# A change to a kernel

A Trainium2 kernel in Tile. Each change is traced through the code before it is run; then its result is given, and at the end why.

## The inputs

From the reference program:

~~~python
D_MODEL = 1024
BATCH = 1
SEQ = 512
DEPTH = 2
CHUNK = 64
N_META = 16
N_HEADS_A = 8
HEAD_DIM = 64
D_A = N_HEADS_A * HEAD_DIM
N_IDX_HEADS = 8
IDX_DIM = HEAD_DIM
TOPK_MAX = 256
POOL_WINDOWS = (2, 4, 8, 16)
N_POOL_GROUPS = len(POOL_WINDOWS)
D_B = D_MODEL // 2
POOL_GROUP_DIM = D_B // N_POOL_GROUPS
Q_BLOCK = 128
ROPE_THETA = 10000.0
EPS = 1e-6
NEG_INF = -1e30
IN_WIDTHS = (D_A, HEAD_DIM, HEAD_DIM, D_A, D_B, D_B, N_IDX_HEADS * IDX_DIM, IDX_DIM, N_IDX_HEADS, 2 * D_MODEL)
D_IN = sum(IN_WIDTHS)
kernel_name = 'hybrid_dsa_pool_gated_block'
_drawn_inputs = setup_inputs
def setup_inputs(seed: int = 0) -> dict:
    key = jax.random.key(seed)
    ks = jax.random.split(key, 12)
    def nrm(k, shape, scale):
        return scale * jax.random.normal(k, shape, jnp.float32)
    return {
        'x': nrm(ks[0], (BATCH, SEQ, D_MODEL), 1.0),
        'meta_tokens': nrm(ks[1], (N_META, D_MODEL), 1.0),
        'norm_gain': 1.0 + nrm(ks[2], (DEPTH, D_MODEL), 0.05),
        'w_in': nrm(ks[3], (DEPTH, D_MODEL, D_IN), D_MODEL ** -0.5),
        'q_norm_gain': 1.0 + nrm(ks[4], (DEPTH, HEAD_DIM), 0.05),
        'k_norm_gain': 1.0 + nrm(ks[5], (DEPTH, HEAD_DIM), 0.05),
        'pool_w': nrm(ks[6], (DEPTH, N_POOL_GROUPS, POOL_GROUP_DIM, POOL_GROUP_DIM), POOL_GROUP_DIM ** -0.5),
        'pool_b': nrm(ks[7], (DEPTH, D_B), 0.02),
        'pool_scale': 1.0 + nrm(ks[8], (DEPTH, D_B), 0.1),
        'w_branch_a': nrm(ks[9], (DEPTH, D_A, D_MODEL), D_A ** -0.5),
        'w_branch_b': nrm(ks[10], (DEPTH, D_B, D_MODEL), D_B ** -0.5),
        'w_out': nrm(ks[11], (DEPTH, D_MODEL, D_MODEL), D_MODEL ** -0.5),
    }
def setup_inputs(seed=0):
    import zlib
    import numpy as np
    out = dict(_drawn_inputs(seed))
    spreads = {}
    factors = {'q_norm_gain': 8.0, 'k_norm_gain': 8.0, 'pool_b': 6.016}
    for name, (base, spread) in spreads.items():
        noise = np.random.default_rng([zlib.crc32(name.encode()), seed]).standard_normal(out[name].shape)
        drawn = base * np.exp(spread * noise) if base else spread * noise
        out[name] = jnp.asarray(drawn.astype(out[name].dtype))
    for name, factor in factors.items():
        out[name] = (out[name] * factor).astype(out[name].dtype)
    return out
~~~

## The kernel

This version passes the check below. Parts that the changes do not touch are left out, as marked.

~~~python
from collections import deque
from contextlib import ExitStack, nullcontext
import concourse.bass as bass
import concourse.tile as tile
from concourse import mybir
from concourse._compat import with_exitstack
F32 = mybir.dt.float32
F32R = mybir.dt.float32r
AF = mybir.ActivationFunctionType
OP = mybir.AluOpType
AX = mybir.AxisListType
D = 1024
KT = D // 128
T = 528
NM = 16
# ... lines 16 to 27 left out
FULL = 1.05
CAP = 1.8
# ... lines 30 to 33 left out
LAG1 = 2
LAG2 = 3
LAG3 = 3
FI = 6
QN = 2
R_IDX = 3
UF = 2
QI = 3
LEAD = 5
NK = [144, 272, 400, 528]
KPARTS = [[(0, 144)], [(0, 272)], [(0, 400)], [(0, 272), (272, 256)]]
KV = 200
class Metered:
    def __init__(self, engine, cost):
        self.engine, self.cost, self.us = engine, cost, 0.0
    def __getattr__(self, name):
        fn = getattr(self.engine, name)
        def call(*a, **k):
            self.us += self.cost(name, *a)
            return fn(*a, **k)
        return call
def cols(ap):
# ... lines 56 to 59 left out
def pe_cost(name, out, a, b):
    if name == "transpose":
        return 0.082 if a.dtype == F32R else 0.107
    n = cols(b)
# ... lines 64 to 66 left out
def dve_cost(name, out, a=None, *rest):
    if name == "memset":
        return 0.08
    n = max(cols(out), cols(a))
    each = 0.00052 if name in ("tensor_copy", "tensor_scalar") else 0.00104
    return {"match_replace": 0.13, "tensor_tensor_reduce": 0.18}.get(name, 0.07) + n * each
@with_exitstack
def tile_block(ctx: ExitStack, tc: tile.TileContext, x, meta, w_in, pool_w, w_a, w_b, w_out, rows, hgain, c_tab, out):
# ... lines 75 to 77 left out
    one = ctx.enter_context(tc.tile_pool(name="one", bufs=1))
    wpool = ctx.enter_context(tc.tile_pool(name="wpool", bufs=2))
    tmp = ctx.enter_context(tc.tile_pool(name="tmp", bufs=2))
    psum = ctx.enter_context(tc.tile_pool(name="psum", bufs=4, space=bass.MemoryType.PSUM))
    ctx.enter_context(tc.manual_schedule(engines={mybir.EngineType.PE, mybir.EngineType.DVE}))
    def f(ap):
        return ap.bitcast(F32)
    BANKS = {"d": 3, "a": 4, "v": 1}
    def bank(tag, dt=F32):
        return psum.tile([128, 512], dt, tag=tag, name=tag, bufs=BANKS[tag])
# ... lines 88 to 97 stand in the diff
        mb = [3784, 4040, 4296, 4552]
        order = [2432, 1664, 1920, 1408, 1152, 0, 256]
        chunks += [[(wi[:, :, c:c + 256], 0)] for c in order]
        chunks += [[(w_rows(w_b[l], c, 512), 0)] for c in (0, 512)]
        by_dma |= set(range(len(chunks) - 8, len(chunks)))
        mixed |= set(range(len(chunks), len(chunks) + 10))
        chunks += [[(wi[:, :, c:c + 256], 0)] for c in (640, 896, *mb, 2760, 3016, 3272, 3528)]
        chunks += [[(w_rows(w_a[l], c, 512), 0)] for c in (0, 512)]
        chunks += [[(w_rows(w_out[l], c, 256), 0)] for c in (0, 256, 512, 768)]
    by_dma |= {len(chunks) - 4, len(chunks) - 3}
    kept_chunk = len(chunks) - 3
    mixed |= {len(chunks) - 2, len(chunks) - 1}
    W = {"load": 0, "prep": 0, "use": 0}
    raws, ready = {}, {}
    def w_place():
        c = W["load"]
        W["load"] += 1
        kt = chunks[c][0][0].shape[1]
        shape = [128, 2, 4, 128] if c in mixed else [128, kt // 2, 2048 // kt]
        raws[c] = [wpool.tile(shape, F32, tag="raw", name="raw", bufs=4) for s in range(2)]
        return c
    def w_fetch(c, s):
        kt = chunks[c][0][0].shape[1]
        if c in mixed:
            src = chunks[c][0][0]
            for eh in range(2):
                nc.sync.dma_start(raws[c][s][:, eh], src[:, 4 * s:4 * s + 4, eh * 128:eh * 128 + 128])
            return
        for src, o in chunks[c]:
            nc.sync.dma_start(raws[c][s][:, :, o:o + src.shape[2]], src[:, s * kt // 2:(s + 1) * kt // 2, :])
    def w_load():
        if W["load"] < len(chunks):
            c = w_place()
            for s in range(2):
                w_fetch(c, s)
    prep_q = deque()
# ... lines 134 to 136 left out
    def prep_one():
        popped[0] += 1
        prep_q.popleft()()
    def w_tile():
        return wpool.tile([128, 1024], F32R, tag="w", name="w", bufs=8)
    def w_prep_enqueue(casts_first=False, after=None):
        c = W["prep"]
        if c >= len(chunks):
            return
        W["prep"] += 1
        kt = chunks[c][0][0].shape[1]
        cols = 2048 // kt
        if c in plain:
            return
        ready[c] = {}
# ... lines 152 to 157 stand in the diff
                if which not in own:
                    own[which] = one.tile([128, KT, 256], F32R, tag=("Ahi", "Alo")[which], name="wo")
                i = len(parts[which])
                t = own[which][:, i:i + kt // 2, :]
            else:
                t = w_tile().rearrange("p (k e) -> p k e", e=cols)
            parts[which].extend(t[:, k] for k in range(kt // 2))
            return t
        his, own = {}, {}
        def high(s):
            his[s] = split(0)
            act.copy(his[s], raws[c][s])
        def low(s):
            dve.tensor_sub(split(1), raws[c][s], f(his[s]))
            if s == 1:
                del raws[c]
                w_load()
        def second():
            low(0)
            high(1)
        def minus(s):
            t = split(1)
            act.activation(t, raws[c][s], AF.Copy, scale=-1.0)
            gp.dma_start(t, raws[c][s], accum_op=OP.add)
        def plus(s):
            t = split(0)
            act.copy(t, raws[c][s])
            if s == 1:
                del raws[c]
                w_load()
                with tc.issue_after(added[0]):
                    first_sum(c + 1)
        def highs():
            with tc.issue_after(after) if after else nullcontext():
                high(0)
                high(1)
        if casts_first:
            prep_q.extend((highs, lambda: low(0), lambda: low(1)))
        elif c in by_dma:
            prep_q.extend((lambda: minus(0), lambda: minus(1), lambda: plus(0)))
            if c in metas:
                prep_q.append(lambda: meta_queries(metas[c], raws[c]))
# ... lines 200 to 205 stand in the diff
    def first_sum(c):
        if c in mixed:
            gp.dma_start(raws[c][0][:, 1], raws[c][0][:, 0], accum_op=OP.add)
    def mixed_prep(c):
        r0, r1 = raws[c]
        blk = {"a11": r0[:, 0], "a21": r0[:, 1], "a12": r1[:, 0], "a22": r1[:, 1]}
        src = {"a11": "a11", "a12": "a12", "a22": "a22", "s3": "a21", "s2": "s2", "s1": "a11", "s4": "a12"}
        ops = ready[c]
        soon = c <= len(chunks) - 2
        def hi(n):
            t = w_tile().rearrange("p (s k e) -> p s k e", s=2, k=4)
            ops[n] = t
            with marked():
                act.copy(t[:, 0], blk[src[n]])
        def lo(n):
            dve.tensor_sub(ops[n][:, 1], blk[src[n]], f(ops[n][:, 0]))
        def i0():
            hi("a12")
            if soon:
                hi("a11")
        def i1():
# ... lines 227 to 230 left out
            gp.dma_start(blk["a12"], blk["s2"], accum_op=OP.add)
            (lo if soon else hi)("a11")
# ... lines 233 to 236 left out
        def i3():
            hi("s2")
        def i4():
            lo("s2")
            hi("s1")
        def i5():
            lo("s1")
            hi("s3")
        def i6():
            lo("s3")
            hi("s4")
            first_sum(c + 1)
        def i7():
            lo("s4")
            hi("a22")
        def i8():
            lo("a22")
            del raws[c]
            w_load()
        def counted(fn):
            def item():
                fn()
# ... lines 259 to 261 left out
        return [counted(fn) for fn in (i0, i1, i2, i3, i4, i5, i6, i7, i8)]
    def flush_prep():
        while prep_q:
            prep_one()
    def chunk(ahead=True):
        flush_prep()
        c = W["use"]
        W["use"] += 1
        if ahead:
            w_prep_enqueue()
        return ready.pop(c)
    pend = deque()
    fill = deque()
    count = [0]
    rate = [1]
    def later(fn, n=2):
        pend.append((count[0] + n, fn))
    def pump(n=1):
        for _ in range(n):
            while fill:
                try:
                    next(fill[0])
                    break
                except StopIteration:
                    fill.popleft()
    credit = [0.0]
    sel = deque()
    spare, seen, share = [0.0], [0.0, 0.0], [FULL]
    def half_done():
        credit[0] += rate[0] / 2
        n = int(credit[0])
        credit[0] -= n
        pump(n)
    def group_done():
        count[0] += 1
        due = [p for p in pend if p[0] <= count[0]]
        for p in due:
            pend.remove(p)
        for p in due:
            p[1]()
        half_done()
        if prep_q and hold[0]:
            hold[0] -= 1
            prep_one()
        spare[0] += share[0] * (pe.us - seen[0]) - (dve.us - seen[1])
        spare[0] = min(spare[0], CAP)
        seen[0], seen[1] = pe.us, dve.us
        while spare[0] > 0 and sel:
            before = dve.us
            try:
                next(sel[0])
            except StopIteration:
                sel.popleft()
            spare[0] -= dve.us - before
        seen[1] = dve.us
# ... lines 317 to 319 left out
    def drain():
        while fill:
# ... lines 322 to 324 left out
    start = one.tile([128, 2, D], F32, tag="D", name="start")
    junk, mt = start[:, 0, :], start[:16, 1, :]
    dma = nc.sync.dma_start
    xt = one.tile([128, 4, D], F32, tag="C", name="xt")
# ... lines 329 to 340 left out
    def spin(n):
        ps = bank("d")
        for _ in range(n):
# ... lines 344 to 346 left out
    first, kv = w_place(), w_place()
    w_fetch(kv, 0)
    dma(consts[:, 128:], c_tab[:, 128:])
    dma(gains, bass.AP(tensor=hgain.tensor, offset=hgain.offset, ap=[[0, 128], [128, 2], [64, 2], [1, 64]]))
    w_fetch(kv, 1)
# ... lines 352 to 362 left out
    act.copy(identr, ident)
# ... lines 364 to 384 left out
        return tmp.tile([128, n], F32, tag=f"sm{n}", name=name, bufs=6)
# ... lines 386 to 388 left out
        return tmp.tile([128, HB], F32, tag="tt", name=name, bufs=6)
# ... lines 390 to 401 left out
    def inv_rms(o, i, eng=gp, more=None):
        half = mhalf[:o.shape[0], :1].to_broadcast(list(o.shape))
        if more is not None:
            eng.tensor_scalar(o, i, more, EPS, op0=OP.add, op1=OP.add)
        elif i is not None:
            eng.tensor_scalar(o, i, EPS, None, op0=OP.add)
# ... lines 408 to 410 left out
    H = hhi, hlo
    NF = [None]
    NM = []
    def norm_half(l, hf, rstd, lag=1, pool=(1, 3, 5, 7), warm_up=False):
        a, n = (0, HB) if hf == 0 else (HB, T - HB)
        rb = bank("a")
# ... lines 417 to 423 left out
        if hf == 0:
            NF[0] = [one.tile([128, 4, T], F32, tag=tag, name="nf") for tag in ("Ahi", "Alo")]
        nf = [NF[0][k // 4][:, k % 4, a:a + n] for k in range(KT)]
        for k in range(KT + lag):
            if k < KT:
# ... lines 429 to 431 left out
                end = act.copy(hhi[:, k, a:a + n], t)
# ... lines 433 to 436 left out
    def by_columns(ps, n, passes):
        for p, (h, w) in enumerate(passes):
            for k in range(KT):
                j = slice(32 * (k % 4), 32 * (k % 4) + 32)
                pe.matmul(ps[j, :n], h(k), w(k), start=p == 0 and k < 4, stop=p == len(passes) - 1 and k >= 4,
                          skip_group_check=True)
    def meta_sum(ps, n, then):
        part = tmp.tile([128, HB], F32, tag="tt", name="part", bufs=6)
        act.copy(part[:, :n], ps[:, :n])
        def add():
            total = bank("a")
            pe.matmul(total[:16, :n], fold[:, :16], part[:, :n], start=True, stop=True)
            then(total)
        later(add, 1)
    def meta_queries(g, raw):
        ps = bank("v")
# ... lines 453 to 460 stand in the diff
            for k in range(KT):
                pe.matmul(ps[:m, :e], h[:, k, s:s + m], w[0][k][:, :e], start=k == 0 and h is hhi, stop=False)
                if h is hlo and k == 3:
                    half_done()
            if mid:
                mid(h is hlo)
        for k in range(KT):
            pe.matmul(ps[:m, :e], hhi[:, k, s:s + m], w[1][k][:, :e], start=False, stop=k == KT - 1)
        return ps
    def plain_mm(ps, t, k, raw):
        s, m = TOK[t]
        pe.matmul(ps[:m, :KV], NF[0][k // 4][:, k % 4, s:s + m], raw[k // 4][:, k % 4, :KV], start=k == 0,
                  stop=k == KT - 1)
    def plain_trio(raw, mid):
        pss = [bank("v"), bank("d"), bank("d")]
        for k in range(KT):
            for t in (1, 2):
                plain_mm(pss[t], t, k, raw)
        mid()
        by_columns(pss[0], KV, [(lambda k: NF[0][k // 4][:, k % 4, 0:32], lambda k: raw[k // 4][:, k % 4, :KV])])
        return pss
    def plain_group(t, raw):
        ps = bank("v" if t == 4 else "d")
# ... lines 484 to 488 left out
    def dense(w, mt_, a, n, rhs=H, kt=KT, late=False):
        ps = bank("d")
        c = slice(mt_ * 128, (mt_ + 1) * 128)
# ... lines 492 to 494 left out
        parts = max(n * kt // 1024, 1)
        for e, (ww, r, k) in enumerate(steps):
            pe.matmul(ps[:, :n], ww[k][:, c], r[:, k, a:a + n], start=e == 0, stop=e == len(steps) - 1)
            if (e + 1) % (len(steps) // parts) == 0 and e + 1 < len(steps):
                (group_done if (e + 1) * 4 // len(steps) == 2 and parts == 4 else half_done)()
        return ps
    def swapped(ap, h):
        return ap.rearrange("p (h a d) -> p h a d", h=h, a=2)[:, :, ::-1, :]
    def kv_post(l, t, ps):
        s, m = TOK[t]
        p2 = ps[:m, :256].rearrange("p (g c) -> p g c", g=2)[:, :, 0:64]
        sq = tmp.tile([128, 64], F32, tag="tt", name="sq", bufs=6)
        ss = small(1, "ss")
        act.activation(sq[:m], ps[:m, 0:64], AF.Square, scale=HD ** -0.5, accum_out=ss[:m])
        rk = small(1, "rk")
        inv_rms(rk[:m], ss[:m])
        t1 = tmp.tile([128, HB], F32, tag="tt", name="t1", bufs=6)
        t2 = tmp.tile([128, HB], F32, tag="tt", name="t2", bufs=6)
        v1 = t1[:m, :128].rearrange("p (g d) -> p g d", g=2)
        for g, (C, S) in enumerate(((Cg, Sg), (ctab, stab))):
            dve.tensor_tensor(v1[:, g], p2[:, g], C[:m, t], op=OP.mult)
# ... lines 516 to 522 left out
        else:
            act.activation(VM, ps[:m, 64:128], AF.Copy, scale=0.5)
            def meta_values():
                rp = bank("a")
                pe.matmul(rp[:, :64], repl, VM, start=True, stop=True)
                vs = tmp.tile([128, HB], F32R, tag="tt", name="vs", bufs=6)
                act.copy(vs[:, :64], rp[:, :64])
                dve.tensor_sub(vs[:, 64:128], rp[:, :64], f(vs[:, :64]))
                for hh in range(2):
                    dve.tensor_scalar(BV[:, hh], f(vs[:, :64]), hm4[:, hh:hh + 1], None, op0=OP.mult)
                    dve.scalar_tensor_tensor(BV[:, hh], f(vs[:, 64:128]), hm4[:, 2 + hh:3 + hh], f(BV[:, hh]),
                                             op0=OP.mult, op1=OP.add)
            later(meta_values, 3)
        gp.tensor_tensor(t1[:m, :128], t1[:m, :128], t2[:m, :128], op=OP.add)
        ks = tmp.tile([128, 4, 128], F32R, tag="P", name="ks", bufs=PB)
        k4 = ks[:m].rearrange("p (g a) (b d) -> p g a b d", g=2, b=2)
        b1 = v1[:, :, None, :].to_broadcast([m, 2, 2, 64])
        def second():
            dve.tensor_scalar(t1[:m, :64], t1[:m, :64], rk[:m], None, op0=OP.mult)
            act.copy(k4[:, :, 0], b1)
        def third():
            dve.tensor_sub(k4[:, :, 1], b1, f(k4[:, :, 0]))
        def trans():
            tp = bank("a", F32R)
            for j in range(4):
                pe.transpose(tp[:, j * 128:j * 128 + m], ks[:m, j, :], identr[:m, :m])
            t4 = f(tp).rearrange("p (g j c) -> p g j c", g=2, j=2)
            act.copy(KK[:, :, s:s + m], t4[:, 0, :, :m])
            act.copy(KI[0][:, :, s:s + m], t4[:, 1, :, :m])
        later(second, 1)
        later(third, 2)
        later(trans, 4)
    def q_post(t, ps, normed, dst, g=0):
        s, m = TOK[t]
        p3 = ps[:m, :256].rearrange("p (h d) -> p h d", h=4)
        t1 = tmp.tile([128, HB], F32, tag="tt", name="t1", bufs=6)
        t2 = tmp.tile([128, HB], F32, tag="tt", name="t2", bufs=6)
        v1 = t1[:m, :256].rearrange("p (h d) -> p h d", h=4)
        C, S = (Cg[:m, t], Sg[:m, t]) if normed else (ctab[:m, t], stab[:m, t])
        dve.tensor_tensor(v1, p3, C[:, None, :].to_broadcast([m, 4, 64]), op=OP.mult)
        dve.tensor_tensor(t2[:m, :256].rearrange("p (h a d) -> p h a d", h=4, a=2), swapped(ps[:m, :256], 4),
                          S.rearrange("p (a d) -> p a d", a=2)[:, None, :, :].to_broadcast([m, 4, 2, 32]), op=OP.mult)
        if normed:
            sq = tmp.tile([128, HB], F32, tag="tt", name="sq", bufs=6)
            act.activation(sq[:m, :256], ps[:m, :256], AF.Square, scale=HD ** -0.5)
            ss = small(4, "ss4")
            rq = small(4, "rq")
        def norms():
            dve.tensor_reduce(ss[:m], sq[:m, :256].rearrange("p (h d) -> p h d", h=4), axis=AX.X, op=OP.add)
            inv_rms(rq[:m] if t == 0 else RQ[:, t - 1, 4 * g:4 * g + 4], ss[:m], gp if l else dve)
        if normed and t == 0:
            norms()
        added[0] = gp.tensor_tensor(t1[:m, :256], t1[:m, :256], t2[:m, :256], op=OP.add).ins
        if normed:
            qs = tmp.tile([128, 544], F32R, tag="L", name="qs", bufs=LB)[:, :512].rearrange("p (h c) -> p h c", h=4)
        else:
            qs = tmp.tile([128, 4, 128], F32R, tag="P", name="qs", bufs=PB)
        def second():
            if normed and t == 0:
                dve.tensor_tensor(v1, v1, rq[:m, :, None].to_broadcast([m, 4, 64]), op=OP.mult)
            act.copy(qs[:m, :, 0:64], v1)
            if normed and t:
                norms()
        def third():
            dve.tensor_sub(qs[:m, :, 64:128], v1, f(qs[:m, :, 0:64]))
        def trans():
            tp = bank("a", F32R)
            for h in range(4):
                pe.transpose(tp[:, h * 128:h * 128 + m], qs[:m, h, :], identr[:m, :m])
            act.copy(dst, f(tp).rearrange("p (h c) -> p h c", h=4)[:, :, :m])
        later(second, 1)
        later(third, QN if normed else QI)
        later(trans, QN + 1 + l if normed else QI + 1)
    SC = {}
    def index_steps(i, g, qS):
        n = NK[i]
        for hh in range(4):
            h = 4 * g + hh
            r = tmp.tile([128, 544], F32, tag="L", name="r", bufs=LB)
            for o, w in KPARTS[i]:
                ps = bank("a")
                pe.matmul(ps[:, :w], qS[:, hh, :], KI[0][:, 0, o:o + w], start=True, stop=False)
                pe.matmul(ps[:, :w], qS[:, hh, :], KI[0][:, 1, o:o + w], start=False, stop=True)
                e = min(w, n - o)
                act.activation(r[:, n - 1::-1] if i == 0 else r[:, o:o + e], ps[:, :e], AF.Relu,
                               scale=wab[:, i, h:h + 1])
            later(lambda h=h, r=r: accumulate(i, h, r), 1)
            yield
    def accumulate(i, h, r):
        n = NK[i]
        if h == 0:
            SC[i] = tmp.tile([128, n], F32, tag=f"sc{i}", name=f"sc{i}", bufs=1)
            dve.tensor_scalar(SC[i], r[:, :n], wsg[:, i, 0:1], 0.0, op0=OP.mult, op1=OP.add)
        else:
            dve.scalar_tensor_tensor(SC[i], r[:, :n], wsg[:, i, h:h + 1], SC[i], op0=OP.mult, op1=OP.add)
        if h == NH - 1:
# ... lines 619 to 622 left out
            if i % 2:
                sel.append(topk_steps([i - 1, i]))
# ... lines 625 to 641 left out
    QS = {}
    SIL = {}
    split_q = []
    def attention(ensure, later_rate, on):
        st, pvs, pms, turned = {}, {}, {}, []
        mid = iter(())
        def logits(u):
# ... lines 649 to 655 left out
            for hh in range(2):
                h = 2 * j + hh
                qS = QS[i, h // 4][:, h % 4, :]
                for pi, (o, w) in enumerate(KPARTS[i]):
                    ps = bank("a")
                    pe.matmul(ps[:, :w], qS, KK[:, 0, o:o + w], start=True, stop=False)
                    pe.matmul(ps[:, :w], qS, KK[:, 1, o:o + w], start=False, stop=True)
                    st[u].append((hh, pi, o, w, ps))
        def soft(u):
# ... lines 665 to 668 left out
            for hh, pi, o, w, ps in st[u]:
# ... lines 670 to 672 left out
                dve.tensor_tensor_reduce(L[hh][:, o:o + e], ps[:, :e], SC[i][:, n - 1::-1] if i == 0 else SC[i][:, o:o + e], 1.0,
                                         3e38 if pi == 0 else mn[:, hh:hh + 1], op0=OP.add, op1=OP.min,
# ... lines 675 to 695 left out
        def turn(u):
# ... lines 697 to 699 left out
            for b0 in range(1, i + 2, 2):
                bs = [b for b in (b0, b0 + 1) if b <= i + 1]
                tp = bank("a")
# ... lines 703 to 706 left out
                pt = tmp.tile([128, 4, 128], F32, tag="P", name="pt", bufs=PB)
                act.copy(pt[:, :2 * len(bs)], tp[:, :256 * len(bs)].rearrange("p (a c) -> p a c", c=128))
                pts.append((bs, pt))
            st[u] = pts
        def values(u):
            i, j = divmod(u, 4)
            if j == 0:
                pvs[i] = bank("v")
# ... lines 715 to 719 left out
        def meta_split(i):
# ... lines 721 to 723 left out
            act.copy(p4[:, :, 0], src)
            later(lambda: dve.tensor_sub(p4[:, :, 1], src, f(p4[:, :, 0])), 1)
            pms[i] = px
        def meta_turn(i):
            tp = bank("a", F32R)
# ... lines 729 to 735 left out
        def gated(i):
            s = TOK[i + 1][0]
            dst = SIL["a"][:, :, s:s + 128]
            dve.tensor_tensor(dst, pvs[i].rearrange("p (a c) -> p a c", a=4), dst, op=OP.mult)
            split_q.append((s, 128))
        for u in range(-1, 18):
            while u == 4 and not SIL["ready"]:
                yield
            mid = meta_attn(qm) if u == 6 and l == 0 else mid if u == 7 else iter(())
# ... lines 745 to 777 left out
    def meta_attn(qm):
        ps = bank("a")
# ... lines 780 to 794 left out
        pt = tmp.tile([128, 4, 2, 16], F32, tag="P", name="pt", bufs=PB)
# ... lines 796 to 801 left out
        dst = SIL["a"][:, :, 0:16]
# ... lines 803 to 805 left out
    def sums_of_h(l, s0, n2):
# ... lines 807 to 820 left out
        def lows(g):
# ... lines 822 to 836 left out
        def high(w, g):
            if w == 0 and not t1_:
                t1_.append(one.tile([128, 2, 4, T // 2], F32R, tag="Alo", name="hsum1"))
            for k, t in back[w, g]:
                act.copy(H[0][:, k, c1] if w else t1_[0][:, 0, k, :n2], t)
        def low(w, g):
            for k, t in back.pop((w, g)):
                hi, lo = [H[s][:, k, c1] if w else t1_[0][:, s, k, :n2] for s in range(2)]
                dve.tensor_sub(lo, t, f(hi))
# ... lines 846 to 865 left out
    def group_of_products(r, base, n2, operands, total, direct, mid=None):
# ... lines 867 to 871 left out
        U, S, X = (bs[i] for i in ROLES[r % 3])
# ... lines 873 to 914 left out
    def mix_gates(sa, zb, ta, s0, n2, operands, splits, alos):
        base = popped[0] - progress[W["use"]]
        for q in range(-2, 8):
            if q == -1:
                share[0] = FULL
            def gate(eh, t, src, in_sheet=False):
# ... lines 921 to 929 left out
                elif q < 4:
# ... lines 931 to 933 left out
                    later(lambda: dve.scalar_tensor_tensor(d, th, 1.0, d, op0=OP.add, op1=OP.mult), 2)
                else:
                    act.activation(ta[j - KT][:, cs], src, AF.Tanh, scale=0.5 * sign)
            def total(eh, t, ps, part):
                cs = slice(s0 + t * n2, s0 + (t + 1) * n2)
                o = sa[:, 2 * q + eh + 4, cs] if q < 0 else sheet(n2, "c")[:, :n2]
                dve.tensor_tensor(o, ps[:, :n2], part, op=OP.add)
# ... lines 941 to 944 left out
            group_of_products(q + 2, base, n2, operands, total, gate, alos if q == 7 else None)
            splits()
            if q == -1:
                later(lambda: SIL.update(ready=True), 4)
    def sums_of_merged(ta):
        c0, c1 = slice(16, 272), slice(272, 528)
        t1 = one.tile([128, 2, 4, 256], F32R, tag="D", name="osum1")
        t4 = []
        t2 = [tmp.tile([128, 4, 128], F32R, tag="P", name="osum2", bufs=PB).rearrange("p (s a) c -> p s (a c)", s=2)
              for _ in range(4)]
        t3 = [tmp.tile([128, 544], F32R, tag="L", name="osum3", bufs=LB)[:, :512].rearrange("p (s c) -> p s c", s=2)
              for _ in range(4)]
        def first(k):
            a0, a1 = ta[k][:, c0], ta[k][:, c1]
            dve.tensor_tensor(a0, a0, a1, op=OP.subtract)
            act.copy(t1[:, 0, k], a0)
            later(lambda: dve.tensor_sub(t1[:, 1, k], a0, f(t1[:, 0, k])), 1)
        def sums(k):
# ... lines 963 to 965 left out
            act.copy(t2[k][:, 0], b1)
            act.copy(t3[k][:, 0], a1)
        def lows(k):
# ... lines 969 to 973 left out
        def last_high(k):
            if not t4:
                t4.append(one.tile([128, 2, 4, 256], F32R, tag="C", name="osum4"))
            act.copy(t4[0][:, 0, k], ta[4 + k][:, c0])
# ... lines 978 to 988 left out
        return first, sums, lows, fourth, last_high, last_low, operands
    def turned_out(j, t):
        tp = bank("a")
# ... lines 992 to 994 left out
        ot = tmp.tile([128, HB], F32, tag="tt", name="ot", bufs=6)
        act.copy(ot[:, :256], tp[:, :256])
        nc.sync.dma_start(out[0, 256 * t:256 * t + 256, 128 * j:128 * j + 128].rearrange("(a p) e -> p a e", a=2),
                          ot[:, :256].rearrange("p (a e) -> p a e", a=2))
    def mix_out(operands):
        base = popped[0] - progress[W["use"]]
        for q in range(2):
            def add(eh, t, src):
                j = 4 + 2 * q + eh
                d = RES[0][:, j, 16 + 256 * t:272 + 256 * t]
                dve.scalar_tensor_tensor(d, src, -0.5 if eh else 0.5, d, op0=OP.mult, op1=OP.add)
                later(lambda: turned_out(j, t), 2)
            def total(eh, t, ps, part):
                o = sheet(256, "c")[:, :256]
                dve.tensor_tensor(o, ps[:, :256], part, op=OP.add)
                add(eh, t, o)
            group_of_products(q, base, 256, operands, total, add)
# ... lines 1012 to 1015 left out
    def x_half(hf, after=None):
# ... lines 1017 to 1019 left out
        for t in ts_:
            s, m = TOK[t]
            src = mt if t == 0 else xt[:, t - 1, :]
            if t == 2:
                dve.tensor_tensor_reduce(RES[0].rearrange("p k t -> p (k t)")[:, :D // 2], src[:, :D // 2],
                                         src[:, :D // 2], 1.0 / D, 0.0, op0=OP.mult, op1=OP.add,
                                         accum_out=ss0[:m, t:t + 1])
                squared = act.activation(junk[:m, :D // 2], src[:, D // 2:], AF.Square, scale=D ** -0.5,
                                         accum_out=ss1[:m]).ins
            else:
                with tc.issue_after(after) if after else nullcontext():
                    squared = act.activation(junk[:m], src, AF.Square, scale=D ** -0.5, accum_out=ss0[:m, t:t + 1]).ins
            marks.append(squared)
        for c in (slice(0, 2), slice(2, 3)) if hf == 0 else (slice(3, 5),):
# ... lines 1034 to 1036 left out
    def x_turned(tiles, squared):
        for t in tiles:
# ... lines 1039 to 1041 left out
            for k0 in range(0, KT, kk):
                tp = bank("v" if t == 0 else "a")
# ... lines 1044 to 1046 left out
                with tc.issue_after(squared):
                    (act.copy if (t, k0) in ((1, 4), (2, 0), (3, 4), (4, 4)) else dve.tensor_copy)(
                        RES[0][:, k0:k0 + kk, s:s + m], tp[:, :kk * m].rearrange("p (k c) -> p k c", k=kk))
    x_turned((1, 0, 2), x_half(0)[-1])
    tp = bank("d")
# ... lines 1052 to 1054 left out
    for b in range(2):
        NM.append(tmp.tile([128, 4, 32], F32, tag="pm", name="nm"))
        act.copy(NM[b], NF[0][b][:, :, 0:32])
    dve.tensor_scalar(psc, parT[:, 24:32], 0.5, None, op0=OP.mult)
    dve.tensor_reduce(fold, ident.rearrange("p (j c) -> p c j", j=4), axis=AX.X, op=OP.add)
    gp.tensor_tensor(hm4, hmask[:, 0:4], hmask[:, 4:8], op=OP.add)
    tables(0, True)
    hooks = {0: lambda: None}
    ends = []
    for l in range(2):
        full = [(0, 0, HB, 0), (1, HB, T - HB, 0)]
# ... lines 1066 to 1090 stand in the diff
            else:
                index_queries(t, 0, w, hooks[1] if t == 1 else None)
# ... lines 1093 to 1100 stand in the diff
        w = chunk()
        kept = dram.tile([128, KT, T], F32, name=f"kept{l}")
        for t in range(1, 5):
            index_queries(t, 1, w)
            for k in (2 * t - 2, 2 * t - 1):
                dma(kept[:, k, :], RES[0][:, k, :])
            group_done()
        s0, n2 = (0, T // 2) if l == 0 else (16, (T - 16) // 2)
        early, late, last_sum, operands = sums_of_h(l, s0, n2)
        def queries(g):
            w = chunk()
            for t in range(1, 5):
                dst = QS[t - 1, g] = tmp.tile([128, 4, 128], F32R, tag="B", name="qq", bufs=8)
                ps = tok_group(t, w)
                later(lambda t=t, ps=ps, dst=dst: q_post(t, ps, True, dst, g), 1)
                group_done()
        tables(l, False)
        sb = one.tile([128, 4, T], F32, tag="D", name="silb")
        for c in range(2):
            w = chunk()
            for mi in range(2):
                j = 2 * c + mi
                for hf, a, n, o in halves:
                    ps = dense(w, mi, a, n)
                    th = sheet(n, "th")
                    act.activation(th[:, :n], ps[:, :n], AF.Tanh, scale=0.5)
                    later(lambda th=th, ps=ps, j=j, a=a, n=n: dve.scalar_tensor_tensor(
                        sb[:, j, a:a + n], th[:, :n], 1.0, ps[:, :n], op0=OP.add, op1=OP.mult), 1)
                    group_done()
# ... lines 1130 to 1138 left out
        def mix(j, u, pj, l=l, pw=pw, sb=sb, mhi=mhi, mlo=mlo, halves=halves):
            b = parT[:, 16 + 4 * l + j:17 + 4 * l + j]
            s = psc[:, 4 * l + j:4 * l + j + 1]
            pss = []
            for hf, a, n, o in halves:
                ps = bank("a")
                pe.matmul(ps[:, :n], pw[:, j, :], pj[:, 16 + a:16 + a + n], start=True, stop=True)
                pss.append(ps)
            def second():
                for (hf, a, n, o), ps in zip(halves, pss):
                    d = sb[:, j, a:a + n]
                    dve.scalar_tensor_tensor(d, ps[:, :n], b, d, op0=OP.add, op1=OP.mult)
                    act.activation(mhi[:, j, a:a + n], d, AF.Copy, scale=s)
            def third():
# ... lines 1153 to 1155 left out
            later(second, 1)
            later(third, 2)
        drain()
        for c in (1, 0):
            w = chunk()
            for mi in (1, 0):
# ... lines 1162 to 1164 left out
                for hf, a, n, o in full:
                    ps = dense(w, mi, a, n)
                    act.copy(u[:, 16 + a:16 + a + n], ps[:, :n])
                    group_done()
                cur, other = u, None
                for e in range(j + 1):
# ... lines 1171 to 1173 left out
                    gp.tensor_tensor(nxt[:, lo_:544], cur[:, lo_:544], cur[:, lo_ - d:544 - d], op=OP.add)
# ... lines 1175 to 1177 left out
                later(lambda j=j, u=u, cur=cur: finish(j, u, cur), UF + j // 2)
                later(lambda j=j, u=u, cur=cur: mix(j, u, cur), UF + 1 + l + j // 2)
        zb = one.tile([128, KT, T], F32, tag="C", name="zb")
# ... lines 1181 to 1183 left out
        sa = one.tile([128, 4, T], F32, tag="D", name="sila")
        SIL.update(a=sa, ready=False)
# ... lines 1186 to 1193 left out
        for _ in range(2):
            late.popleft()()
        late.appendleft(lambda: None)
        for c in range(2):
            w = chunk()
# ... lines 1199 to 1201 left out
            for mi in range(4):
                j = 4 * c + mi
                if l and j == KT - 1:
                    spare[0] -= 1.8
                for hf, a, n, o in halves:
                    ps = dense(w, mi, a, n, (mhi, mlo), 4)
                    act.copy(zb[:, j, a:a + n], ps[:, :n])
                    if late and (l == 1 or hf):
                        late.popleft()()
                    group_done() if hf else half_done()
        hold[0] = 10 ** 6
        last_sum()
        fill.append(attend())
# ... lines 1215 to 1218 left out
        def splits():
            while split_q:
                a, n = split_q.pop(0)
                act.copy(ahi[:, :, a:a + n], sa[:, :, a:a + n])
                alo_q.append((a, n))
# ... lines 1224 to 1232 left out
        for c in range(2):
            w = chunk()
            if l and c:
                first, sums, lows, fourth, last_high, last_low, operands = sums_of_merged(ta)
            for mi in range(4):
                j = 4 * c + mi
                for hf, a, n, o in (halves if l == 0 else [(0, 16, HB - 16, 0), (1, HB, T - HB, 0)]):
                    ps = dense(w, mi, a, n, (ahi, alo), 4, True)
                    d = ta[j][:, a:a + n]
                    dve.scalar_tensor_tensor(d, d, 1.0, ps[:, :n], op0=OP.add, op1=OP.mult)
                    dve.tensor_add(d, d, zb[:, j, a:a + n])
                    act.copy(hhi[:, j, a:a + n], d)
# ... lines 1245 to 1249 left out
                    if hf:
                        group_done()
# ... lines 1252 to 1256 left out
        if l == 0:
# ... lines 1258 to 1262 left out
            def out_group(w, mi, j, halves):
                for hf, a, n, o in halves:
                    ps = dense(w, mi, a, n, late="k" if j == hf == 0 else False)
                    d = RES[0][:, j, a:a + n]
                    dve.scalar_tensor_tensor(d, ps[:, :n], 0.5, d, op0=OP.mult, op1=OP.add)
                    if j == 0:
                        act.activation(sq[:, a:a + n], d, AF.Square, scale=D ** -0.5)
                    elif j < KT - 1:
                        t = tmp.tile([128, HB], F32, tag="tt", name="tq", bufs=6)
                        act.activation(t[:, :n], d, AF.Square, scale=D ** -0.5)
                        gp.tensor_tensor(sq[:, a:a + n], sq[:, a:a + n], t[:, :n], op=OP.add)
                    else:
                        t = last[hf] = tmp.tile([128, HB], F32, tag="tt", name="tl", bufs=6)
                        act.activation(t[:, :n], d, AF.Square, scale=D ** -0.5)
                    group_done()
            last = {}
            def stats(hf):
                sp = bank("a")
# ... lines 1281 to 1285 left out
                c = slice(0, 3) if hf == 0 else slice(3, 5)
                for m, cc in ((16, slice(0, 1)), (128, slice(1, 3))) if hf == 0 else ((128, c),):
                    dve.tensor_scalar(mm[:m, cc], sp[:m, cc], EPS, None, op0=OP.add)
                inv_rms(mm[:, c], None)
            for c in range(2):
                w = chunk()
                for mi in range(2):
                    out_group(w, mi, 2 * c + mi, halves)
            w2 = chunk()
            flush_prep()
            w3 = chunk(ahead=False)
            for hs in (halves[:1], halves[1:]):
                for c, w in ((2, w2), (3, w3)):
                    for mi in range(2):
                        out_group(w, mi, 2 * c + mi, hs)
                    if c == 2 and hs[0][0] == 1:
                        w_prep_enqueue()
                if hs[0][0] == 0:
                    later(lambda: stats(0), 1)
                    later(lambda: norm_half(1, 0, mm, LAG2), 2)
            hooks = {0: lambda: stats(1), 1: lambda hf: None if hf else norm_half(1, 1, mm, LAG3)}
        else:
            def rows(c, t, w, half=lambda: None):
                s, m = TOK[t]
                tp = bank("a")
                for b in range(2):
                    pe.transpose(tp[:, b * 128:(b + 1) * 128], RES[0][:, 2 * c + b, s:s + 128], ident)
                rt = tmp.tile([128, HB], F32, tag="tt", name="rt", bufs=6)
                mark[0] = act.copy(rt[:, :256], tp[:, :256]).ins
                ps = bank("d")
# ... lines 1316 to 1323 left out
                group_done()
                ot = tmp.tile([128, HB], F32, tag="tt", name="ot", bufs=6)
                dve.scalar_tensor_tensor(ot[:, :256], ps[:, :256], 0.5, rt[:, :256], op0=OP.mult, op1=OP.add)
                nc.sync.dma_start(out[0, s - 16:s + 112, c * 256:(c + 1) * 256], ot[:, :256])
            w = chunk()
            for t in range(1, 5):
                first(t - 1)
                later(lambda k=t - 1: sums(k), 1)
                later(lambda k=t - 1: lows(k), 2)
                rows(0, t, w)
            w = chunk()
            for t in range(1, 4):
                rows(1, t, w)
            later(lambda: [fourth(k) for k in range(4)], 1)
            later(lambda: [last_high(k) for k in (0, 1)], 1)
            later(lambda: [last_high(k) for k in (2, 3)], 2)
            later(lambda: [last_low(k) for k in (0, 1)], 3)
            later(lambda: [last_low(k) for k in (2, 3)], 4)
# ... lines 1342 to 1344 left out
_OUT = (1, 512, 1024)
# ... lines 1346 to 1368 left out
def kernel(**inputs):
# ... lines 1370 to 1378 left out
    for name, a in given:
        arrays[f"in_{name}_dram"] = a
        args.append(nc.dram_tensor(f"in_{name}_dram", a.shape, mybir.dt.from_np(a.dtype), kind="ExternalInput").ap())
    args.append(nc.dram_tensor("out_0_dram", _OUT, F32, kind="ExternalOutput").ap())
# ... lines 1383 to 1386 left out
~~~

## The check

Each version is built for the chip and then run in the instruction-level simulator with its race detector on. The run must end, and the outputs must be finite and agree with the reference within bounds. A version can fail by a data race, a semaphore race, a deadlock, NaN or inf, wrong values, a read of memory that it has not written, or a refusal by the build. The simulator fills memory that was never written with NaN and refuses most reads of bytes that still belong to an earlier tile. Tile gives a tile its slot at its first write; tiles of one tag take their slots in the order in which the code first writes them, while other ready work may be reordered; a deadlock over slots is found when the kernel is built.

## Change 1, to the kernel above

~~~diff
--- before.py
+++ after.py
@@ -88,10 +88,12 @@
     def w_rows(w, c0, cols):
         return w.rearrange("(k p) e -> p k e", p=128)[:, :, c0:c0 + cols]
     chunks = []
-    mixed, by_dma, plain = set(), set(), set()
+    mixed, by_dma, plain, joint = set(), set(), set(), set()
     metas = {7: 0, 8: 1}
     for l in range(2):
         wi = w_rows(w_in[l], 0, w_in.shape[2])
+        if l:
+            joint.add(len(chunks))
         chunks.append([(wi[:, :, 2176:2432], 0)])
         plain.add(len(chunks))
         chunks.append([(wi[:, :, 512:640], 0), (wi[:, :, 2688:2816], 128)])
@@ -152,6 +154,9 @@
         if c in mixed:
             prep_q.extend(mixed_prep(c))
             return
+        if c in joint:
+            prep_q.extend(joint_prep(c))
+            return
         parts = ready[c] = ([], [])
         def split(which):
             if c == kept_chunk:
@@ -200,6 +205,41 @@
             prep_q.append(lambda: plus(1))
         else:
             prep_q.extend((lambda: high(0), second, lambda: low(1)))
+    def joint_prep(c):
+        his, los = ready[c] = ([], [])
+        two = []
+        def parts(p, i):
+            k = slice(2 * (p % 2), 2 * (p % 2) + 2)
+            return (slice(0, 256), raws[c][p // 2][:, k, :]), (slice(256, 256 + KV), raws[c + 1][p // 2][:, k, :KV])
+        def place(p, which):
+            if which == 0 and p < 2:
+                if not two:
+                    two.append(one.tile([128, 2, 1024], F32R, tag="D", name="wj"))
+                t = two[0][:, p]
+            else:
+                t = w_tile()
+            t = t[:, :2 * (256 + KV)].rearrange("p (k e) -> p k e", k=2)
+            (his, los)[which].extend(t[:, k] for k in range(2))
+            return t
+        def high(p):
+            t = place(p, 0)
+            for e, r in parts(p, 0):
+                act.copy(t[:, :, e], r)
+            return t
+        def low(p):
+            t = place(p, 1)
+            for e, r in parts(p, 0):
+                dve.tensor_sub(t[:, :, e], r, f(hi[p][:, :, e]))
+            if p == 3:
+                del raws[c]
+                w_load()
+        hi = {}
+        def step(p):
+            if p < 4:
+                hi[p] = high(p)
+            if p:
+                low(p - 1)
+        return [lambda p=p: step(p) for p in range(5)]
     added, mark = [None], [None]
     def marked():
         return tc.issue_after(mark[0]) if mark[0] else nullcontext()
@@ -453,8 +493,7 @@
         by_columns(ps, 256, [(lambda k: NM[k // 4][:, k % 4, :], lambda k: raw[k // 4][:, k % 4, :])])
         dst = qm[:, 4 * g:4 * g + 4, :]
         later(lambda: meta_sum(ps, 256, lambda total: q_post(0, total, True, dst, g)), 1)
-    def tok_group(t, w, mid=None):
-        e = 256
+    def tok_group(t, w, mid=None, e=256):
         s, m = TOK[t]
         ps = bank("d")
         for h in H:
@@ -1066,25 +1105,43 @@
         halves = full if l == 0 else [(1, 16, T - 16, 0)]
         KI[0] = one.tile([128, 2, T], F32R, tag="C", name="KI")
         rate[0], share[0] = R_IDX, FULL
-        def index_queries(t, g, w, mid=None):
+        def index_queries(t, g, w, mid=None, e=256):
             qi = tmp.tile([128, 4, 128], F32R, tag="B", name="qi", bufs=8)
-            ps = tok_group(t, w, mid)
+            ps = tok_group(t, w, mid, e)
             later(lambda: q_post(t, ps, False, qi), 1)
+            if e > 256:
+                later(lambda: kv_post(l, t, ps[:, 256:]), 1)
             later(lambda: fill.append(index_steps(t - 1, g, qi)), FI)
         kv = W["use"] + 1
-        pss = plain_trio(raws[kv], hooks[0])
         if l == 0:
+            pss = plain_trio(raws[kv], hooks[0])
             w_prep_enqueue(True)
-        w = chunk()
+        w = chunk(l == 0)
         W["use"] += 1
         if l == 0:
             squared = x_half(1, halved)
             hooks[1] = lambda hf: x_turned((3 + hf,), squared[hf])
-        for t in (1, 2):
-            later(lambda t=t, ps=pss[t]: kv_post(l, t, ps), 1)
-        later(lambda ps=pss[0]: meta_sum(ps, KV, lambda total: kv_post(l, 0, total)), 1)
-        group_done()
-        for what, t in (("q", 1), ("q", 2), ("k", 3), ("k", 4), ("q", 3), ("q", 4)):
+            for t in (1, 2):
+                later(lambda t=t, ps=pss[t]: kv_post(l, t, ps), 1)
+            later(lambda ps=pss[0]: meta_sum(ps, KV, lambda total: kv_post(l, 0, total)), 1)
+            group_done()
+        else:
+            W["prep"] += 1
+            for t in range(1, 5):
+                mid = {1: lambda second: hooks[0]() if second else None,
+                       2: lambda second: hooks[1](second)}.get(t)
+                index_queries(t, 0, w, mid, 256 + KV)
+                group_done()
+                if t == 2:
+                    ps = bank("v")
+                    by_columns(ps, KV, [(lambda k: NF[0][k // 4][:, k % 4, 0:32],
+                                         lambda k: raws[kv][k // 4][:, k % 4, :KV])])
+                    later(lambda ps=ps: meta_sum(ps, KV, lambda total: kv_post(l, 0, total)), 1)
+                    w_prep_enqueue(True)
+                if t == 3:
+                    del raws[kv]
+                    w_load()
+        for what, t in (("q", 1), ("q", 2), ("k", 3), ("k", 4), ("q", 3), ("q", 4)) if l == 0 else ():
             if what == "k":
                 ps = plain_group(t, raws[kv])
                 later(lambda t=t, ps=ps: kv_post(l, t, ps), 1)
@@ -1093,8 +1150,8 @@
                 if (l, t) == (0, 1):
                     ends.append(norm_half(0, 1, rstd, LAG1))
             group_done()
-            if (what, t) == (("q", 2) if l == 0 else ("k", 3)):
-                w_prep_enqueue(True, None if l else ends[0])
+            if (what, t) == ("q", 2):
+                w_prep_enqueue(True, ends[0])
             if (what, t) == ("k", 4):
                 del raws[kv]
                 w_load()
~~~

### Trace

**Step 1. Hunks in diff order.**
- Set `joint` gains layer 1's first chunk, called c here. Chunk c+1 stays in `plain`.
- `w_prep_enqueue` sends c to `joint_prep`.
- `joint_prep` builds eight hi and eight lo operands of 456 columns. It uses tag "D" (`wj`, 8192 bytes) and six "w" tiles, and reads `raws[c]` and `raws[c + 1]`.
- `tok_group` and `index_queries` take `e`. With `e > 256` a `kv_post` on `ps[:, 256:]` is also queued.
- In layer 1 `plain_trio` goes. A loop over t = 1..4 makes q and kv together, with by_columns into bank "v" after t = 2, and the hooks move. The old what/t loop runs only for layer 0.

**Step 2. Shapes of the joint product.** `t[:, :2 * (256 + KV)]` takes 912 of 1024 columns, and each k slice holds 456. The output `ps[:m, :456]` fits 512 fp32, which is the one PSUM bank that the Trainium skill (PSUM page) allows a matmul. `kv_post` reads columns 0:64 and 128:192 of `ps[:, 256:]`, which land at 256:320 and 384:448, all written. p runs 0..3 with two k each, so `w[0][k]` has eight entries in k order. The shapes hold.

**Step 3. Raw tiles and counters.** "raw" has 4 buffers, two per chunk. Does `raws[c + 1]` exist when `high(0)` reads it? Preparing w2 loads c and preparing w3 loads c+1, so both are placed. `low(3)` deletes `raws[c]` and loads c+2. `chunk(l == 0)` skips the enqueue, and `W["prep"] += 1` steps over the plain chunk as its early return did. `W["use"] += 1` remains. The enqueue after t = 2 therefore prepares c+2, which has been loaded. At t = 3 `del raws[kv]` loads c+3, after by_columns has been emitted. The indices agree.

**Step 4. "w" slots and `wj`.** Eight slots are held by w2 and w3. The joint enqueue comes after w2's last group. Two `group_done` calls follow, so at most steps 0 and 1 are popped there, and `chunk` flushes the rest. Tiles low0, high2, low1 and high3 fit w2's four slots. Tiles low2 and low3 wait for w3's slots, whose matmuls are already earlier on PE. That clears. On tag "D", `sila` was last read before the output products. The tag of the layer-0 `sq` buffer is in left-out lines, so nothing is concluded from it.

**Step 5. Hooks.** At t = 1 the second `mid` call runs `stats(1)`. At t = 2 the first runs `norm_half(1, 1, mm, LAG3)`. Both precede t = 3, the first group that needs tokens from the second half. The order is kept.

**Step 6. PSUM banks.** "d" has 3. Each ps is consumed by posts due at its own `group_done`, so ps4 takes ps1's bank after its readers have been emitted. "v" has one user here. No cycle appears.

**Step 7. The "tt" slots, `bufs=6`.** Do a q_post and a kv_post per group still fit? In `q_post`, `t1` lives until `third`, due QI = 3 groups later, and `t2` until the gp add. In `kv_post`, `sq` is brief, `t1` lives until `third` two groups later, and `t2` until the gp add. Call the group_done after t = n Gn. `later(..., 1)` registered before Gn is due at Gn, and due items run in list order.
- G1: q1, k1. The lasting tiles are t1q1 and t1k1.
- G2: q2, k2. The lasting tiles are t1q1, t1k1, t1q2, t1k2. While k2 runs, three are held (t1q1, t1k1, t1q2), and sq or t1k2 with t2k2 fit.
- After G2 by_columns registers `meta_sum`, due at G3.

**Step 8. G3.** `third` of k1 runs first and frees t1k1. Then `meta_sum` writes `part` ("tt") and queues `add` for G4. q3 adds t1q3. The held tiles are t1q1, t1q2, t1k2, part, t1q3: five. k3 writes sq, which is released, and then t1k3: six. t2k3 has no slot. Is this already fatal? `part` is released by the `fold` matmul on PE at G4. PE's path there is t = 4's matmuls, which need normalized tokens and a "d" bank that earlier DVE work supplies. PE can therefore reach it while DVE waits. G3 stalls but passes.

**Step 9. G4.** Due items in list order:
- `third` of q1 frees t1q1, and `third` of k2 frees t1k2.
- `add` calls `kv_post(l, 0, total)`, which adds the lasting t1k0. Held: t1q2, t1q3, t1k3, t1k0.
- `q_post(4)` adds t1q4, and its t2 goes after the gp add. Held: five.
- `kv_post(4)`: sq takes the sixth slot and gives it back. t1k4 takes it, through `dve.tensor_tensor(v1[:, g], p2[:, g], C[:m, t], op=OP.mult)`. t2k4 needs a seventh.

Who can release one?
- t1q2 waits for `third` of q2, due at G5.
- t1k3 waits for `third` of k3, due at G5.
- t1q3 and t1k0 wait for `third`, due at G6.
- t1q4 waits for its `third`, due at G7.
- t1k4 waits for k4's own later steps.

Every one of these `third` calls is a `dve.tensor_sub` emitted after `kv_post(4)`.

**Step 10. Can DVE run them first?** `tc.manual_schedule(engines={mybir.EngineType.PE, mybir.EngineType.DVE})` keeps DVE in program order. The line that fills kv's t2 is left out, but `gp.tensor_tensor(t1[:m, :128], t1[:m, :128], t2[:m, :128], op=OP.add)` shows that t2 is written before it. Its source is the PSUM product, which GpSimd cannot read by the Trainium skill (PSUM page), and the tensor multiply is DVE work. Even if another engine wrote t2, `second` and `third` of k4 on DVE need the gp add, but the G5 items of q2 are listed earlier; only then could the circle open. With t2 on DVE, as q_post's twin writes it, DVE stands at t2k4, and the slots wait for DVE.

**Step 11. Check against the old order.** In the old layer 1 the posts were k1 and k2, then k0 and q1, then q2, k3, k4, q3, q4, one per group. The worst moment held t1k1, t1k2, t1k0, t1q1 and one t2: five of six. The count does not contradict the passing code. The joint loop raises the demand to seven.

**Step 12. Weighing.** Shapes, raw chunks, "w" slots and hooks hold. The "tt" circle at the fourth joint group arises on any schedule that keeps DVE in order, and builder scheduling meets it before any value is computed. The forecast is a slot deadlock found while the kernel is built. The remaining doubt is the left-out line that writes kv's t2.

Verdict before the run: it deadlocks (chance of passing: 6 in 100).

### Result

The version deadlocked.

~~~text
DeadlockException: Deadlock detected!
Tile raw_5820 (needed by I-5822, InstDMACopy from kernel.py::129) is waiting for a slot of tag 'raw' (without tag= or offset=, a tile's tag is its name) of pool 'wpool' (bufs=4); all of that tag's slots are held by raw_5534, raw_5535, raw_5741, raw_5742.
Tile qs_5719 (needed by I-5790, InstTensorCopy from kernel.py::622) is waiting for a slot of tag 'P' of pool 'tmp' (bufs=4); all of that tag's slots are held by ks_5593, ks_5672, qs_5576, qs_5655.
Tile t2_5806 (needed by I-5808, InstTensorTensor from kernel.py::53) is waiting for a slot of tag 'tt' of pool 'tmp' (bufs=6); all of that tag's slots are held by t1_5650, t1_5714, t1_5726, t1_5781, t1_5793, t1_5805.
If the tiles on a line above must be live at the same time, raise bufs= for their tag or give some of them another tag.
  line 1440, in kernel: with tile.TileContext(nc) as tc:
~~~

## Trying a fix

Step 9 found this circle: t1_5650 is q2's, t1_5714 and t1_5726 are q3's and k3's, t1_5781 is k0's, t1_5793 and t1_5805 are the fourth group's, and t2_5806 is seventh for six "tt" slots. Layer 1's index posts must release t1 one group sooner.

~~~diff
--- before.py
+++ after.py
@@ -631,6 +631,6 @@
             act.copy(dst, f(tp).rearrange("p (h c) -> p h c", h=4)[:, :, :m])
         later(second, 1)
-        later(third, QN if normed else QI)
-        later(trans, QN + 1 + l if normed else QI + 1)
+        later(third, QN if normed else QI - l)
+        later(trans, QN + 1 + l if normed else QI + 1 - l)
     SC = {}
     def index_steps(i, g, qS):
@@ -1128,4 +1128,8 @@
         else:
             W["prep"] += 1
+            ps = bank("v")
+            by_columns(ps, KV, [(lambda k: NF[0][k // 4][:, k % 4, 0:32],
+                                 lambda k: raws[kv][k // 4][:, k % 4, :KV])])
+            later(lambda ps=ps: meta_sum(ps, KV, lambda total: kv_post(l, 0, total)), 1)
             for t in range(1, 5):
                 mid = {1: lambda second: hooks[0]() if second else None,
@@ -1134,8 +1138,4 @@
                 group_done()
                 if t == 2:
-                    ps = bank("v")
-                    by_columns(ps, KV, [(lambda k: NF[0][k // 4][:, k % 4, 0:32],
-                                         lambda k: raws[kv][k // 4][:, k % 4, :KV])])
-                    later(lambda ps=ps: meta_sum(ps, KV, lambda total: kv_post(l, 0, total)), 1)
                     w_prep_enqueue(True)
                 if t == 3:
~~~

With q's third after two groups, "tt" peaks at six in G2 and G3, five in G4; "P" gets its slots too. A hidden fault also goes: index_steps(0) starts at G6, but k0's trans came at G8, so KI columns 0 to 15 were unwritten. Starting by_columns before the loop puts it at G6, ahead of the pump. The risk is the exact fit. Chance of passing: 77 in 100.

The patched version passed the check.

The run confirms that the patched version builds and agrees with the reference; it was not run on a chip. The patch cures the slot cycle for the check. The shorter lag also covers layer 1's second index head group, whose need for it no run shows, and gives up a group between `second` and `third`. Neither hunk was tested alone, and no run showed the unwritten `KI` columns.

## Why change 1 failed

The deciding rule is that a slot wait cannot end when the slots' last readers stand later on the same in-order engine than the waiting write. The order comes from `manual_schedule`, which names DVE. Before the change, q and kv products of one token were posted in different groups, which kept one slot spare.

The "raw" line follows from the DVE stall. Tag "P" also waits, since `trans` of q1 and of k1 comes at group 5, and PE's group 5 likely needs lows that stand behind the stall.

The code, recounted, holds a second fault, which no run reached. Tile makes a read wait only for writes that come before it in program order. `index_steps(0)` would be emitted at group 6, two groups before `trans` writes the meta keys. The old layer 1 wrote them at group 6 and began the steps at group 7.

On a chip. The build stops while the instructions are being ordered, so no program exists and nothing reaches a chip.

The trace in hindsight. The forecast was right, and by the true cause. Step 9 decided it, and the old peak in step 11 holds. Step 10 rested on a left-out line for the engine that writes t2; the metered wrapper's line, named for I-5808, settles it as DVE. Step 8's claim that group 3 passes is borne out by t1_5781, which is written only in group 4; the message does not show the stall. Step 4 left the tag "D" question open; the patched version, which still places `wj` there, passed. The trace never counted tag "P", whose wait the message lists, nor compared the group in which token 0's keys are written with the group in which `index_steps(0)` reads them.

To carry over. When a change puts two post-processing chains into each group of a delayed queue, list at every group the temporaries of each tag still awaiting their delayed last reader, and see whether that reader stands later in the same in-order engine than the write needing the slot. Count every shared tag, here "P" as well as "tt". When a producer moves in the queue, check too that its write is still emitted before the first delayed read.
